# A change to a kernel

A Trainium2 kernel in Tile. Each change is traced through the code before it is run; then its result is given, and at the end why.

## The reference

~~~python
import math
import jax, jax.numpy as jnp
from jax import lax
import numpy as np
D_MODEL = 1024
BATCH = 1
SEQ = 1024
DEPTH = 2
N_MIXERS = 2
N_HEADS = 16
HEAD_DIM = D_MODEL // N_HEADS
CONV_WIDTH = 3
BRANCHES = ((128, 1), (512, 4), (2048, 16))
NUM_BUCKETS = 32
MAX_DISTANCE = 2048
D_FF = ((8 * D_MODEL // 3 + 255) // 256) * 256
EPS = 1e-6
NEG_INF = -1e30
kernel_name = "hybrid_shortconv_dilated_attn_swiglu"
def rms_norm(x, g):
    xf = x.astype(jnp.float32)
    y = xf * lax.rsqrt(jnp.mean(xf * xf, axis=-1, keepdims=True) + EPS)
    return (y * g.astype(jnp.float32)).astype(x.dtype)
def t5_bucket(dist):
    exact = NUM_BUCKETS // 2
    df = jnp.maximum(dist, 1).astype(jnp.float32)
    large = exact + (jnp.log(df / exact) / math.log(MAX_DISTANCE / exact)
                     * (NUM_BUCKETS - exact)).astype(jnp.int32)
    large = jnp.minimum(large, NUM_BUCKETS - 1)
    return jnp.where(dist < exact, dist, large)
def short_conv_mixer(h, w_in, conv_k, w_out):
    b, c, u = jnp.split(h @ w_in, 3, axis=-1)
    y = lax.conv_general_dilated(
        c * u, conv_k[:, None, :].astype(u.dtype),
        window_strides=(1,), padding=[(CONV_WIDTH - 1, 0)],
        dimension_numbers=("NWC", "WIO", "NWC"),
        feature_group_count=D_MODEL)
    return (b * y) @ w_out
def dilated_branch(q, k, v, rel_bias, window, dilation):
    bsz, seq, nh, dh = q.shape
    blk = window // dilation
    L = seq // dilation
    nb = -(-L // blk)
    Lp = nb * blk
    def sub(t):
        t = t.reshape(bsz, L, dilation, nh, dh).transpose(0, 2, 1, 3, 4)
        t = jnp.pad(t, ((0, 0), (0, 0), (0, Lp - L), (0, 0), (0, 0)))
        return t.reshape(bsz, dilation, nb, blk, nh, dh)
    def with_prev(t):
        prev = jnp.pad(t, ((0, 0), (0, 0), (1, 0), (0, 0), (0, 0), (0, 0)))[:, :, :-1]
        return jnp.concatenate([prev, t], axis=3)
    qb = sub(q)
    kk = with_prev(sub(k))
    vv = with_prev(sub(v))
    s = jnp.einsum("brnqhd,brnkhd->brnhqk", qb, kk,
                   preferred_element_type=jnp.float32) * (HEAD_DIM ** -0.5)
    qi = jnp.arange(blk)[:, None]
    ki = jnp.arange(2 * blk)[None, :]
    rel = qi + blk - ki
    band = (rel >= 0) & (rel <= blk)
    valid_start = (jnp.arange(nb)[:, None, None] > 0) | (ki >= blk)[None]
    mask = band[None] & valid_start
    bias = rel_bias[t5_bucket(jnp.clip(rel, 0) * dilation)]
    s = s + bias.transpose(2, 0, 1).astype(jnp.float32)
    s = jnp.where(mask[:, None], s, NEG_INF)
    lse = jax.nn.logsumexp(s, axis=-1)
    p = jnp.exp(s - lse[..., None])
    o = jnp.einsum("brnhqk,brnkhd->brnqhd", p.astype(v.dtype), vv,
                   preferred_element_type=jnp.float32)
    o = o.reshape(bsz, dilation, Lp, nh, dh)[:, :, :L]
    o = o.transpose(0, 2, 1, 3, 4).reshape(bsz, seq, nh, dh)
    lse = lse.transpose(0, 1, 2, 4, 3).reshape(bsz, dilation, Lp, nh)[:, :, :L]
    lse = lse.transpose(0, 2, 1, 3).reshape(bsz, seq, nh)
    return o, lse
def dilated_attention_mixer(h, w_qkv, w_out, rel_bias):
    bsz, seq, _ = h.shape
    qkv = (h @ w_qkv).reshape(bsz, seq, 3, N_HEADS, HEAD_DIM)
    q, k, v = qkv[:, :, 0], qkv[:, :, 1], qkv[:, :, 2]
    outs, lses = [], []
    for window, dilation in BRANCHES:
        o, l = dilated_branch(q, k, v, rel_bias, window, dilation)
        outs.append(o)
        lses.append(l)
    alpha = jax.nn.softmax(jnp.stack(lses, axis=0), axis=0)
    o = jnp.sum(alpha[..., None] * jnp.stack(outs, axis=0), axis=0)
    return o.reshape(bsz, seq, D_MODEL).astype(h.dtype) @ w_out
def swiglu(h, w_gate, w_up, w_down):
    return (jax.nn.silu(h @ w_gate) * (h @ w_up)) @ w_down
def setup_inputs(seed: int = 0) -> dict:
    key = jax.random.key(seed)
    ks = jax.random.split(key, 14)
    n_conv = (DEPTH + 1) // 2
    n_attn = DEPTH // 2
    f32 = jnp.float32
    nrm = lambda k, shape, scale: jax.random.normal(k, shape, f32) * scale
    return {
        "x": nrm(ks[0], (BATCH, SEQ, D_MODEL), 1.0),
        "mix_norm": 1.0 + nrm(ks[1], (DEPTH, D_MODEL), 0.05),
        "ffn_norm": 1.0 + nrm(ks[2], (DEPTH, D_MODEL), 0.05),
        "final_norm": 1.0 + nrm(ks[3], (D_MODEL,), 0.05),
        "conv_w_in": nrm(ks[4], (n_conv, D_MODEL, 3 * D_MODEL), D_MODEL ** -0.5),
        "conv_kernel": nrm(ks[5], (n_conv, CONV_WIDTH, D_MODEL), CONV_WIDTH ** -0.5),
        "conv_w_out": nrm(ks[6], (n_conv, D_MODEL, D_MODEL), D_MODEL ** -0.5),
        "attn_w_qkv": nrm(ks[7], (n_attn, D_MODEL, 3 * D_MODEL), D_MODEL ** -0.5),
        "attn_w_out": nrm(ks[8], (n_attn, D_MODEL, D_MODEL), D_MODEL ** -0.5),
        "rel_bias": nrm(ks[9], (NUM_BUCKETS, N_HEADS), 0.2),
        "ffn_w_gate": nrm(ks[10], (DEPTH, D_MODEL, D_FF), D_MODEL ** -0.5),
        "ffn_w_up": nrm(ks[11], (DEPTH, D_MODEL, D_FF), D_MODEL ** -0.5),
        "ffn_w_down": nrm(ks[12], (DEPTH, D_FF, D_MODEL), D_FF ** -0.5),
    }
def reference(x, mix_norm, ffn_norm, final_norm, conv_w_in, conv_kernel, conv_w_out,
              attn_w_qkv, attn_w_out, rel_bias, ffn_w_gate, ffn_w_up, ffn_w_down):
    for i in range(DEPTH):
        h = rms_norm(x, mix_norm[i])
        j = i // N_MIXERS
        if i % N_MIXERS == 0:
            x = x + short_conv_mixer(h, conv_w_in[j], conv_kernel[j], conv_w_out[j])
        else:
            x = x + dilated_attention_mixer(h, attn_w_qkv[j], attn_w_out[j], rel_bias)
        h = rms_norm(x, ffn_norm[i])
        x = x + swiglu(h, ffn_w_gate[i], ffn_w_up[i], ffn_w_down[i])
    return rms_norm(x, final_norm)
_drawn_inputs = setup_inputs
def setup_inputs(seed=0):
    import zlib
    import numpy as np
    out = dict(_drawn_inputs(seed))
    spreads = {}
    factors = {'rel_bias': 3.245}
    for name, (base, spread) in spreads.items():
        noise = np.random.default_rng([zlib.crc32(name.encode()), seed]).standard_normal(out[name].shape)
        drawn = base * np.exp(spread * noise) if base else spread * noise
        out[name] = __import__('jax').numpy.asarray(drawn.astype(out[name].dtype))
    for name, factor in factors.items():
        out[name] = (out[name] * factor).astype(out[name].dtype)
    return out
~~~

## The kernel

This version passes the check below. Parts that the changes do not touch are left out, as marked.

~~~python
import math
from contextlib import ExitStack
import numpy as np
import concourse.bass as bass
import concourse.tile as tile
from concourse import bass_isa, mybir
from concourse._compat import with_exitstack
F32 = mybir.dt.float32
F32R = mybir.dt.float32r
AF = mybir.ActivationFunctionType
ALU = mybir.AluOpType
PSUM = bass.MemoryType.PSUM
DRAM = bass.MemoryType.DRAM
S = 1024
D = 1024
DF = 2816
H = 16
KT = D // 128
FT = DF // 128
HALF = 512
NPAIR = H // 2
EPS = 1e-6
NEG = -1e30
NBUCKET = 32
MAXDIST = 2048
CH = 3
NSP = 9
WINOGRAD = (1, 2, 6, 5, 7, 3, 4)
DOWN = [f for c in range(0, NSP, CH) for a in range(2) for f in range(2 * c + a, 2 * (c + CH), 2)]
DOWN += range(2 * NSP, FT)
PAGES = 41
SOFT = 4
# ... lines 33 to 40 left out
NG = G3 + 64
def t5_bucket(dist):
    exact = NBUCKET // 2
    df = np.maximum(dist, 1).astype(np.float32)
    large = exact + (np.log(df / np.float32(exact)) / np.float32(math.log(MAXDIST / exact))
                     * np.float32(NBUCKET - exact)).astype(np.int32)
    return np.where(dist < exact, dist, np.minimum(large, NBUCKET - 1))
def bucket_rows():
    oh = np.zeros((NBUCKET + 1, NG), np.float32)
    def put(col, steps, dilation, ok):
        oh[t5_bucket(np.array(steps * dilation))[()] if ok else NBUCKET, col] = 1.0
    for f in range(N1):
        e, a = f // A1 - 15, f % A1 - 7
# ... lines 54 to 56 left out
        e, a = f // A2 - 3, f % A2 - 31
        d = 4 * a + e
        put(G0 + N2 - 1 - f, d, 4, 0 <= d <= 128)
    for a in range(64):
        put(G3 + 63 - a, a, 16, True)
    return oh
def view(t, off, dims):
    return bass.AP(tensor=t.tensor, offset=t.offset + off, ap=[t.ap[0]] + [list(d) for d in dims])
@with_exitstack
def trunk(ctx: ExitStack, tc: tile.TileContext, x, gains_in, cwi, ck, cwo, wqkv, wo, relb,
          wg, wu, wd, oneh, ident, out):
    nc = tc.nc
    consts = ctx.enter_context(tc.tile_pool(name="consts", bufs=1))
    pages = ctx.enter_context(tc.tile_pool(name="pages", bufs=1))
    psum = ctx.enter_context(tc.tile_pool(name="psum", bufs=8, space=PSUM))
    dram = ctx.enter_context(tc.tile_pool(name="dram", bufs=1, space=DRAM))
    ctx.enter_context(tc.manual_schedule())
    def page(name, dt=F32):
        return pages.tile([128, 1024], dt, name=name, tag="page", bufs=PAGES)
    scope = {}
    def half_page(name, dt=F32):
        return scope["pool"].tile([128, 512], dt, name=name, tag="half", bufs=scope["halves"])
    def bank():
        return psum.tile([128, 512], F32, name="bank", tag="bank")
    def half(h):
        return slice(h * HALF, (h + 1) * HALF)
    gains = consts.tile([128, 5, KT], F32)
    taps = consts.tile([128, KT, 3], F32)
    ones = consts.tile([128, 128], F32)
    eye = consts.tile([128, 128], F32)
    eps = consts.tile([128, 1], F32)
    zcol = consts.tile([128, 2, 1], F32)
    def split(src, dst=None):
        w = src.shape[1]
        if dst is None:
            if w <= HALF:
                t = page("w", F32R)
                dst = t[:, :w], t[:, HALF:HALF + w]
            else:
                dst = page("w_hi", F32R)[:, :w], page("w_lo", F32R)[:, :w]
        hi, lo = dst
        nc.scalar.activation(hi, src, AF.Copy)
        nc.vector.tensor_tensor(out=lo, in0=src, in1=hi, op=ALU.subtract)
        return hi, lo
    raw_src, raw_tile, raw_state = [], {}, [0]
    ops, made, op_state = [], {}, [0, 0]
    def load_raw(upto):
        while raw_state[0] < min(upto + 1, len(raw_src)):
            i = raw_state[0]
            raw_tile[i] = page("raw")
            nc.sync.dma_start(raw_tile[i][:, :raw_src[i].shape[1]], raw_src[i])
            raw_state[0] += 1
    def get_raw(i, ahead=2):
        load_raw(i + ahead)
        return raw_tile[i]
    def ensure(upto):
        while op_state[0] < min(upto + 1, len(ops)):
            made[op_state[0]] = ops[op_state[0]][1]()
            op_state[0] += 1
    def take(key, ahead=1):
        i = op_state[1]
        assert ops[i][0] == key, (ops[i][0], key)
        ensure(i + ahead)
        op_state[1] += 1
        return made.pop(i)
    def add_slab(key, src):
        i = len(raw_src)
        raw_src.append(src)
        ops.append((key, lambda: split(get_raw(i)[:, :src.shape[1]])))
    def add_pair(u, src0, src1, eng, ahead):
        i = len(raw_src)
        raw_src.extend((src0, src1))
        t = {}
        w = src0.shape[1] // 2
        def combo(a, b, op):
            c = half_page("combo")[:, :w]
            eng.tensor_tensor(out=c, in0=a, in1=b, op=op)
            return c
        def raw(m, n, h):
            load_raw(i + ahead(m))
            return raw_tile[i + n][:, h * w:h * w + w]
        def s2():
            t["s1"] = combo(raw(6, 1, 0), raw(6, 1, 1), ALU.add)
            t["s2"] = combo(t["s1"], raw(6, 0, 0), ALU.subtract)
            return split(t["s2"])
        make = {
            1: lambda: split(raw(1, 0, 0)), 2: lambda: split(raw(2, 0, 1)),
            6: s2, 5: lambda: split(t.pop("s1")),
            7: lambda: split(combo(raw(7, 0, 0), raw(7, 1, 0), ALU.subtract)), 4: lambda: split(raw(4, 1, 1)),
            3: lambda: split(combo(raw(3, 0, 1), t.pop("s2"), ALU.subtract)),
        }
        return {m: (("m", u, m), f) for m, f in make.items()}
    for j in range(KT):
        for part in (1, 2, 0):
            add_slab(("ci", j, part), cwi[part * KT + j])
        if j in (4, KT - 1):
            g = j // 5
            for n in range(KT):
                add_slab(("co", g, n), cwo[n][:, g * 512:(g + 1) * 512])
    def ffn_order():
        order = [(0, 1), (1, 1), (0, 2), (1, 2), (2, 1), (2, 2), (0, 6), (0, 7), (0, 5), (0, 4), (0, 3),
                 (1, 6), (1, 5), (1, 7), (2, 6), (1, 4), (1, 3), (2, 5), (2, 7), (3, 1), (3, 2), (2, 4), (2, 3)]
        for u in range(3, FT - 1):
            order += [(u, 6), (u, 5), (u, 7), (u + 1, 1), (u + 1, 2)]
            if u < FT - 2:
                order += [(u, 4), (u, 3)]
        u = FT - 1
        return order + [(u, 6), (u - 1, 4), (u, 5), (u, 7), (u - 1, 3), (u, 4), (u, 3)]
    def ffn_slabs(i):
        units = []
        for u in range(FT):
            w = (wg, wu)[u % 2][i]
            units.append(add_pair((i, u), w[u - u % 2], w[u - u % 2 + 1], nc.vector,
                                  lambda m, u=u: 1 if u < 2 else 3))
        ops.extend(units[u][m] for u, m in ffn_order())
        for c in range(0, NSP, CH):
            cols = slice(c * 256, (c + CH) * 256)
            for n in range(0, KT, 4):
                two = [add_pair((i, c, n + b), wd[i, n + b][:, cols], wd[i, n + b + 1][:, cols],
                                nc.gpsimd,
                                lambda m, b=b: (3, 3, 6, 6, 4, 4, 5)[m - 1] - b) for b in (0, 2)]
                ops.extend(t[m] for m in WINOGRAD for t in two)
        for n in range(KT):
            add_slab(("d", i, n), wd[i, n][:, NSP * 256:])
    ffn_slabs(0)
    for p in range(NPAIR):
        for part in (1, 0, 2):
            add_slab(("qkv", p, part), wqkv[part * KT + p])
    for g in range(2):
        for n in range(KT):
            add_slab(("ao", g, n), wo[n][:, g * 512:(g + 1) * 512])
    ffn_slabs(1)
    def product(w, ks, acts, banks):
        whi, wlo = w
        n = len(ks)
        for i, k in enumerate(ks):
            ahi, alo = acts[k]
            a = slice(i * 128, (i + 1) * 128)
            first, last = i == 0, i == n - 1
            for (c0, c1), b in banks.items():
                s = slice(c0, c1)
                b = b[:, :c1 - c0]
                nc.tensor.matmul(b, whi[:, a], ahi[:, s], start=first, stop=False)
                nc.tensor.matmul(b, whi[:, a], alo[:, s], start=False, stop=False)
                nc.tensor.matmul(b, wlo[:, a], ahi[:, s], start=False, stop=last)
            yield
    def run(*gens):
        for _ in zip(*gens):
            pass
        for g in gens:
            for _ in g:
                pass
    HALVES = ((0, HALF), (HALF, S))
    def two_banks():
        return {c: bank() for c in HALVES}
    def both(w, ks, acts):
        banks = two_banks()
        run(product(w, ks, acts, banks))
        return banks
    X = [None] * KT
    class Norm:
        def __init__(self, gi):
            self.g = gi
            self.h = {}
            self.acc = self.rstd = None
        def gain(self, k):
            return gains[:, self.g, k:k + 1]
        def square(self, k, c0=0, c1=S, eng=nc.vector):
            s = slice(c0, c1)
            if self.acc is None:
                self.acc = page("acc")
                self.rstd = page("rstd")
            if k == 0:
                nc.scalar.activation(self.acc[:, s], X[k][:, s], AF.Square)
            else:
                sq = page("sq")
                nc.scalar.activation(sq[:, s], X[k][:, s], AF.Square)
                eng.tensor_tensor(out=self.acc[:, s], in0=self.acc[:, s], in1=sq[:, s], op=ALU.add)
        def add(self, k):
            hi, lo = page("h_hi", F32R), page("h_lo", F32R)
            nc.scalar.activation(hi, X[k], AF.Identity, scale=self.gain(k))
            nc.vector.scalar_tensor_tensor(lo, X[k], self.gain(k), hi, op0=ALU.mult, op1=ALU.subtract)
            self.h[k] = (hi, lo)
            self.square(k)
        def stats(self, c0, c1):
            w = c1 - c0
            nt = w // 128
            b = bank()
            for t in range(nt):
                nc.tensor.matmul(b[:, t:t + 1], self.acc[:, c0 + 128 * t:c0 + 128 * t + 128], ones[:, 0:1],
                                 start=True, stop=True)
            r = consts.tile([128, KT], F32, name="r", tag="r", bufs=2)
            nc.scalar.activation(r[:, :nt], b[:, :nt], AF.Sqrt, scale=1.0 / D, bias=eps)
            nc.vector.reciprocal(r[:, :nt], r[:, :nt])
            diags = []
            for p0 in range(0, nt, 4):
                n = min(4, nt - p0)
                diag = half_page("diag")
                nc.vector.tensor_tensor(out=view(diag, 0, [[128, n], [1, 128]]),
                                        in0=view(eye, 0, [[0, n], [1, 128]]),
                                        in1=view(r, p0, [[1, n], [0, 128]]), op=ALU.mult)
                diags.append((c0 + 128 * p0, 128 * n, diag))
            yield
# ... lines 260 to 263 left out
    def add_to_x(n, banks):
        for (c0, c1), b in banks.items():
            nc.vector.tensor_tensor(out=X[n][:, c0:c1], in0=X[n][:, c0:c1], in1=b[:, :c1 - c0], op=ALU.add)
    tables = dram.tile([H, G3], F32, name="tables")
    def bias_tables():
        rel = consts.tile([NBUCKET + 1, H], F32, name="rel")
# ... lines 270 to 287 left out
        nc.vector.tensor_tensor(out=d, in0=b2, in1=b3, op=ALU.min)
        nc.vector.tensor_tensor(out=d, in0=d, in1=m, op=ALU.subtract)
        nc.scalar.activation(d, d, AF.Exp)
        nc.scalar.activation(d, d, AF.Ln, bias=1.0)
        nc.vector.tensor_tensor(out=b2, in0=m, in1=d, op=ALU.add)
        nc.gpsimd.dma_start(tables[:, 0:G0], t[0][:H, :G0])
        nc.gpsimd.dma_start(tables[:, G0:G3], t[1][:H, :N2])
    def conv(norm, group1):
        tab = bias_tables()
        z = {}
        for j in range(KT):
            groups = [page("groups") for h in range(2)]
            if j == 0:
# ... lines 301 to 307 left out
                for c in HALVES:
                    run(product(w, range(KT), norm.h, {c: pb[c]}))
                    run(stats)
            else:
                pc = both(take(("ci", j, 1)), range(KT), norm.h)
                pu = both(take(("ci", j, 2)), range(KT), norm.h)
            for h, k in enumerate(HALVES):
# ... lines 315 to 320 left out
                nc.gpsimd.tensor_copy(pad(groups[h], 1, 31), pad(groups[h], 512, 31))
                nc.gpsimd.tensor_copy(pad(groups[h], 0, 1), pad(groups[0], 543, 1) if h else zcol)
            ys = []
            for h in range(2):
                y = half_page("y")
                tap = lambda w: groups[h][:, 32 * w:32 * w + 512]
                nc.vector.tensor_scalar(y, tap(0), taps[:, j, 0:1], None, op0=ALU.mult)
                nc.vector.scalar_tensor_tensor(y, tap(1), taps[:, j, 1:2], y, op0=ALU.mult, op1=ALU.add)
                nc.vector.scalar_tensor_tensor(y, tap(2), taps[:, j, 2:3], y, op0=ALU.mult, op1=ALU.add)
                ys.append(y)
            if j:
# ... lines 332 to 346 left out
    def load_x(*ns):
        for n in ns:
            X[n] = page("x")
            nc.sync.dma_start(X[n], spill[n])
    class Swiglu:
        def __init__(self, i, norm):
            self.i, self.norm = i, norm
            self.b = {m: [None] * 4 for m in range(1, 8)}
            self.f, self.xg, self.xd = {}, {}, {}
        def scaled(self, n, h, t, x=None):
            rstd = self.norm.rstd[:, half(h)]
            if x is None:
                nc.vector.scalar_tensor_tensor(t, X[n][:, half(h)], self.norm.gain(n), rstd, op0=ALU.mult, op1=ALU.mult)
            else:
                nc.vector.tensor_tensor(out=t, in0=x, in1=rstd, op=ALU.mult)
            return t
        def hi(self, m, k, t, eng=nc.vector):
            p = page("b", F32R)
            self.b[m][k] = p[:, :HALF], p[:, HALF:]
            nc.scalar.activation(p[:, :HALF], t, AF.Copy)
            return lambda: eng.tensor_tensor(out=p[:, HALF:], in0=t, in1=p[:, :HALF], op=ALU.subtract)
        def first_half(self):
            lo = None
            for k in range(KT):
                t = self.scaled(k, 0, half_page("hcol"))
                if k < 4:
                    self.f[k] = t
                nxt = self.hi(1 + k // 4, k % 4, t)
                if lo:
                    lo()
                lo = nxt
                yield
            lo()
        def gained(self, n):
            t = X[n][:, half(0)]
            nc.scalar.activation(t, X[n][:, half(1)], AF.Identity, scale=self.norm.gain(n))
            self.xg[n] = t
            if n >= 4:
                self.xd[n - 4] = X[n - 4][:, half(1)]
                eng = nc.vector if n == KT - 1 else nc.gpsimd
                eng.tensor_tensor(out=self.xd[n - 4], in0=t, in1=self.xg[n - 4], op=ALU.subtract)
        def second_half(self):
            tt = lambda eng, out, a, b, op: eng.tensor_tensor(out=out, in0=a, in1=b, op=op)
            lo = lambda: None
            rstd = self.norm.rstd[:, half(1)]
            t2s = []
            for k in range(4):
                tt(nc.vector, self.xd[k], self.xd[k], rstd, ALU.mult)
                t2 = X[4 + k][:, half(1)]
                t2s.append(t2)
                tt(nc.vector, t2, self.xd[k], self.f[k], ALU.add)
                nxt = self.hi(6, k, t2)
                lo()
                lo = nxt
                if k == 1:
                    yield
            lo()
            yield
            los = [self.hi(7, k, self.xd[k]) for k in range(4)]
            for f in los:
                f()
            for k in range(4):
                tt(nc.gpsimd, self.xg[k], self.xg[k], rstd, ALU.mult)
            for k in range(4):
                tt(nc.gpsimd, self.xg[4 + k], self.xg[4 + k], rstd, ALU.mult)
                hi, lo = self.b[2][k]
                tt(nc.gpsimd, t2s[k], hi, t2s[k], ALU.subtract)
                tt(nc.gpsimd, t2s[k], t2s[k], lo, ALU.add)
            yield
            lo = lambda: None
            for k in range(4):
                tt(nc.vector, self.xg[k], self.xg[k], self.f[k], ALU.subtract)
                nxt = self.hi(5, k, self.xg[k])
                lo()
                lo = nxt
            lo()
            yield
            los = [self.hi(m, k, t) for k in range(4) for m, t in ((4, t2s[k]), (3, self.xg[4 + k]))]
            for f in los:
                f()
            X[:] = [None] * KT
        def mm(self, u, m, b, start=False, ahead=2):
            hi, lo = take(("m", (self.i,) + u, m), ahead)
            n = len(self.b[m])
            for k, (bhi, blo) in enumerate(self.b[m]):
                a = slice(k * 128, k * 128 + 128)
                nc.tensor.matmul(b, hi[:, a], bhi, start=start and k == 0, stop=False, skip_group_check=True)
                nc.tensor.matmul(b, hi[:, a], blo, start=False, stop=False, skip_group_check=True)
                nc.tensor.matmul(b, lo[:, a], bhi, start=False, stop=k == n - 1, skip_group_check=True)
        def hidden(self, filled):
            st, gate, quads = {}, {}, {}
            def out(u, c, v):
                if u % 2 == 0:
                    g = half_page("gate") if v.tensor.name in banks else v
                    nc.scalar.activation(g, v, AF.Silu)
                    gate[c] = g
                    return
                g = gate.pop(c)
                nc.vector.tensor_tensor(out=g, in0=v, in1=g, op=ALU.mult)
                if u // 2 >= NSP:
                    nc.gpsimd.dma_start(hid_dram[self.i][u - 1 + c[0]][:, half(c[1])], g)
                    return
                quads[c] = g
                if c != (0, 1):
                    m = {(0, 0): 1, (1, 0): 2, (1, 1): 3}[c]
                    nc.gpsimd.dma_start(part_dram[self.i][u // 2, m], g)
                    return
                t = {m: half_page("hsum") for m in (4, 5, 6, 7)}
                for m, a, b, op in ((5, quads[0, 1], quads[0, 0], ALU.subtract),
                                    (7, quads[1, 1], quads[0, 1], ALU.subtract),
                                    (6, t[7], quads[0, 0], ALU.add), (4, quads[1, 0], t[6], ALU.subtract)):
                    nc.gpsimd.tensor_tensor(out=t[m], in0=a, in1=b, op=op)
                for m in t:
                    nc.gpsimd.dma_start(part_dram[self.i][u // 2, m], t[m])
            def save(b):
                t = half_page("part")
                nc.scalar.activation(t, b, AF.Copy)
                return t
            def add(t, b):
                nc.vector.tensor_tensor(out=t, in0=t, in1=b, op=ALU.add)
                return t
            banks = set()
            def new_bank():
                b = bank()
                banks.add(b.tensor.name)
                return b
            for n, (u, m) in enumerate(ffn_order()):
                d = st.setdefault(u, {})
                if m == 1:
                    d["p"] = new_bank()
                    self.mm((u,), 1, d["p"], True)
                    d["u1"] = save(d["p"])
                elif m == 2:
                    q = new_bank()
                    self.mm((u,), 2, q, True)
                    d["q"] = q
                elif m == 6:
                    self.mm((u,), 6, d["p"])
                    d["u2"] = save(d["p"])
                elif m == 5:
                    d["r"] = new_bank()
                    self.mm((u,), 5, d["r"], True)
                elif m == 7:
                    self.mm((u,), 7, d["p"])
                    d["u3"] = save(d["p"])
                elif m == 4:
                    self.mm((u,), 4, d["p"])
                    out(u, (1, 0), d.pop("p"))
                else:
                    self.mm((u,), 3, d["r"])
                    out(u, (0, 1), add(d.pop("u2"), d.pop("r")))
                if m in (5, 7) and "u3" in d and "r" in d:
                    out(u, (1, 1), add(d.pop("u3"), d["r"]))
                if m == 2 and u > 2 or (u, m) == (0, 5):
                    for x in (u,) if u else (0, 1, 2):
                        out(x, (0, 0), add(st[x].pop("u1"), st[x].pop("q")))
                filled(n)
        def load(self, f, hid):
            t = page("hin")
            nc.sync.dma_start(t, hid_dram[self.i][f])
            hid[f] = split(t)
        def run(self, stats, last_step, after, final=None):
            prep = []
            base = op_state[1]
            def at(u, m):
                return base + ffn_order().index((u, m))
            def filled(n):
                if n == 0:
                    next(stats)
                    last_step()
                    ensure(at(2, 2))
                if n == 1:
                    run(stats)
                    prep.append(self.second_half())
                    next(prep[0])
                    ensure(at(0, 6))
                    next(prep[0])
                    ensure(at(0, 7))
                    next(prep[0])
                if n == 6:
                    next(prep[0])
                    ensure(at(0, 3))
                if n == 7:
                    next(prep[0], None)
                if ffn_order()[n][0] == FT - 1 and n >= at(FT - 1, 2) - base:
                    ensure(base + n + 2)
                    next(feed, None)
                if n == at(FT - 1, 7) - base:
                    load_x(0, 2)
                    ensure(at(FT - 1, 3) + 6)
            feed = self.feed(0)
            self.hidden(filled)
            for c in range(0, NSP, CH):
                self.down(c, 0, feed)
                feed = self.feed(c + CH) if c + CH < NSP else self.feed_last()
                self.down(c, 4, feed)
            ks = range(2 * NSP, FT)
            if final:
                final(("d", self.i), ks, self.hid)
                return
            for n in range(KT):
                add_to_x(n, both(take(("d", self.i, n)), ks, self.hid))
                after(n)
        def feed(self, c):
            tiles = None
            for m in WINOGRAD + (None,):
                new = None
                if m:
                    new = [half_page("hin") for k in range(CH)]
                    for k in range(CH):
                        nc.sync.dma_start(new[k], part_dram[self.i][c + k, m])
                if tiles:
                    lows = [self.hi(last, k, t, nc.gpsimd if c == 0 and k == 2 else nc.vector)
                            for k, t in enumerate(tiles)]
                    for lo in lows:
                        lo()
                tiles, last = new, m
                if m:
                    self.b[m] = [None] * CH
                    yield
        def feed_last(self):
            self.hid = {}
            for f in range(2 * NSP, FT):
                self.load(f, self.hid)
                yield
        def down(self, c, n, feed):
            p, r = {}, {}
            later = {2: (1,), 6: (3,), 5: (4,), 7: (6,), 3: (5,), 4: (7,)}
            def add(n, h, b):
                nc.vector.tensor_tensor(out=X[n][:, half(h)], in0=X[n][:, half(h)], in1=b, op=ALU.add)
            for m in WINOGRAD:
                for k in (n, n + 2):
                    if m == 1:
                        p[k] = bank()
                    if m == 5:
                        r[k] = bank()
                    b = bank() if m == 2 else r[k] if m in (3, 5) else p[k]
                    self.mm((c, k), m, b, m in (1, 2, 5), 4)
                    add(*{1: (k, 0), 2: (k, 0), 6: (k, 1), 5: (k + 1, 1), 7: (k + 1, 1), 3: (k, 1), 4: (k + 1, 0)}[m], b)
                next(feed, None)
                if c == n == 0:
                    load_x(*later.get(m, ()))
    def by_columns(key, ks, acts, pieces, each, between):
        w = {}
        for i, piece in enumerate(pieces):
            for n in range(KT):
                if i == n == 0:
                    w.update({m: take(key + (m,)) for m in range(4)})
                    ensure(op_state[1])
                    banks = {m: {piece: bank()} for m in range(4)}
                    run(*[product(w[m], ks, acts, banks[m]) for m in banks])
                elif i or n > 3:
                    if i == 0:
                        w[n] = take(key + (n,))
                    banks = {n: {piece: bank()}}
                    run(product(w[n], ks, acts, banks[n]))
                add_to_x(n, banks[n])
                each(n, piece)
                between(i, n)
    spill = [dram.tile([128, 1024], F32, name=f"spill{n}") for n in range(KT)]
    part_dram = [{(q, m): dram.tile([128, HALF], F32, name=f"part{i}_{q}_{m}") for q in range(NSP) for m in range(1, 8)}
                 for i in range(2)]
    hid_dram = [[dram.tile([128, 1024], F32, name=f"hid{i}_{f}")
                 for f in range(FT)] for i in range(2)]
    def into_ffn(i, norm):
        sw = Swiglu(i, norm)
        pre = []
        def step(k):
            next(pre[0], None)
            sw.gained(k)
        def group1(key, ks, acts):
            def between(j, n):
                nc.scalar.dma_start(spill[n][:, half(j)], X[n][:, half(j)])
                if j == 0:
                    return
                if n == 1:
                    pre.append(norm.stats(0, HALF))
                    next(pre[0])
                elif n == 2:
                    run(pre.pop())
                    pre.append(sw.first_half())
                elif n > 2:
                    for k in ((0, 1), (2, 3), (4, 5), (6,), ())[n - 3]:
# ... lines 630 to 632 left out
            by_columns((key, 1), ks, acts, HALVES,
                       lambda n, c: norm.square(n, *c, eng=nc.gpsimd if n < KT - 1 else nc.vector), between)
        def last_step():
            step(KT - 1)
            run(pre[0])
        return sw, group1, norm.stats(HALF, S), last_step
    def load_bias(h):
        t = scope["pool"].tile([128, L1 + L2], F32, name="bias", tag="bias", bufs=2)
        base = tables.offset + h * G3
        for r4 in range(4):
            nc.sync.dma_start(t[32 * r4:32 * r4 + 32, 0:L1],
                              bass.AP(tensor=tables.tensor, offset=base + A1 * r4, ap=[[4 * A1, 4], [1, 8], [1, L1]]))
        nc.sync.dma_start(t[:, L1:L1 + L2], bass.AP(tensor=tables.tensor, offset=base + G0,
                                                    ap=[[A2, 4], [1, 32], [1, L2]]))
        return t
    odram = [dram.tile([128, 1024], F32, name=f"odram{n}") for n in range(NPAIR)]
    def blk(j):
        return (j // 4) * HALF + (j % 4) * 8
    def attention(norm):
        KS, KB, QS, QLO, VT, VB = {}, {}, {}, {}, {}, {}
        vx = scope["pool"].tile([128, 16, 192], F32, name="vx", tag="vx", bufs=1)
        nc.vector.memset(vx[:, :, 64:128], 1.0)
        in_class = lambda t, off=0: view(t, off, [[32, 4], [128, 4], [1, 32]])
        def class_dst(t, h):
            return view(t, h * HALF, [[128, 4], [32, 4], [1, 32]])
        def to_blocks(dst, src):
            for h in range(2):
                nc.scalar.activation(view(dst, h * HALF, [[128, 4], [8, 16], [1, 8]]),
                                     view(src, h * HALF, [[8, 4], [32, 16], [1, 8]]), AF.Copy)
        parts = {}
        def qkv(p, first=False):
            parts[p] = {}
            held = []
            def evacuate(part, h, b):
# ... lines 667 to 676 left out
                if part == 1:
                    nc.vector.tensor_tensor(out=class_dst(t, 0), in0=in_class(b), in1=in_class(rstd), op=ALU.mult)
                else:
                    nc.vector.scalar_tensor_tensor(t, b, 0.125, rstd, op0=ALU.mult, op1=ALU.mult)
            stats = None
            for part in (1, 0, 2):
                w = take(("qkv", p, part))
                for h in range(2):
                    b = bank()
                    yield from product(w, range(KT), norm.h, {HALVES[h]: b})
                    held.append((part, h, b))
                    if first and (part, h) in ((0, 0), (0, 1)):
                        stats = stats or norm.stats(0, S)
                        next(stats, None)
                    if not first or part == 2 or (part, h) == (0, 1):
                        for e in held:
                            evacuate(*e)
                        held.clear()
                    yield
        def split_kq(p):
# ... lines 697 to 701 left out
            (ka, kb), (qa, qb) = KS[p], QS[p]
            sub = lambda out, a, b: nc.vector.tensor_tensor(out=out, in0=a, in1=b, op=ALU.subtract)
            copy = lambda out, a: nc.scalar.activation(out, a, AF.Copy)
            for h in range(2):
# ... lines 706 to 721 left out
        def transposes(p):
            v, vb = VT.pop(p), VB.pop(p)
            for g in range(4):
                b = bank()
                for i in range(4):
                    u = 4 * g + i
                    src = (vb if u < 8 else v)[:, u % 8 * 128:u % 8 * 128 + 128]
                    nc.tensor.transpose(b[:, i * 128:(i + 1) * 128], src, eye)
                for a in range(2):
                    nc.scalar.activation(vx[:, 4 * g:4 * g + 4, 128 * a:128 * a + 64],
                                         view(b, 64 * a, [[128, 4], [1, 64]]), AF.Copy)
                yield
        def scores(p, a, st):
# ... lines 735 to 740 left out
            def mm(o, k, u, qoff, qdims):
                k = k[:, u * 128:u * 128 + 128]
                nc.tensor.matmul(o, k, view(qs, qoff, qdims), start=True, stop=False)
                nc.tensor.matmul(o, k[part], view(q2, qoff, qdims), start=False, stop=True)
            kd = [[128, 4], [1, 32]]
            for c in range(2):
# ... lines 747 to 750 left out
                for ih in range(2):
                    nc.vector.tensor_tensor(out=view(lf, ih * HALF + 64 * c, [[128, 4], [32, 2], [1, 32]]),
                                            in0=view(b, 128 * ih, [[32, 4], [256, 2], [1, 32]]),
                                            in1=view(bias, L1 + L2 - 1 - 32 * ih, [[-A2, 4], [0, 2], [-1, 32]]),
                                            op=ALU.add)
                yield
            b = bank()
            for r4 in range(4):
                mm(b[:, 128 * r4:128 * r4 + 128], ks, 4 + r4, HALF + r4 * 32, kd)
            nc.vector.tensor_tensor(out=view(lh, 0, [[128, 4], [32, 4], [1, 32]]),
                                    in0=view(b, 0, [[32, 4], [128, 4], [1, 32]]),
                                    in1=view(bias, L1 + L2 - 1, [[-A2, 4], [0, 4], [-1, 32]]), op=ALU.add)
            m = page("m")
            st["m"] = m
            nc.vector.tensor_tensor(out=m[:, HALF:], in0=lf[:, HALF:], in1=lh, op=ALU.max)
            yield
            for j in range(0, 8, 2):
                b = bank()
                for i in range(2):
                    jj = j + i
                    if jj < 7:
                        mm(b[:, 256 * i:256 * i + 256], kb, jj,
                           blk(jj), [[blk(jj + 1) - blk(jj), 2], [32, 16], [1, 8]])
                    else:
                        mm(b[:, 256:384], kb, jj, blk(jj), [[32, 16], [1, 8]])
                nc.vector.tensor_tensor(out=view(ld, blk(j), [[32, 16], [8, 2], [1, 8]]),
                                        in0=view(b, 0, [[8, 16], [256, 2], [1, 8]]),
                                        in1=view(bias, L1 - 1, [[-A1, 16], [0, 2], [-1, 8]]), op=ALU.add)
                n = 2 if j < 6 else 1
                step = blk(j + 2) - blk(j + 1) if n == 2 else 8
                nc.vector.tensor_tensor(out=view(lp, blk(j + 1), [[32, 16], [step, n], [1, 8]]),
                                        in0=view(b, 128, [[8, 16], [256, n], [1, 8]]),
                                        in1=view(bias, L1 - 1 - 8, [[-A1, 16], [0, n], [-1, 8]]), op=ALU.add)
                if j == 2:
                    nc.vector.tensor_tensor(out=m[:, :HALF], in0=lf[:, :HALF], in1=ld[:, :HALF], op=ALU.max)
# ... lines 786 to 794 left out
        def softmax(st):
            lf, lh, ld, lp, mb = (st[n] for n in ("lf", "lh", "ld", "lp", "mb"))
            for dst, m in ((lf, mb), (lh, mb[:, HALF:]), (ld, mb),
                           (view(lp, 8, [[32, 16], [1, 24]]), view(mb, 8, [[32, 16], [1, 24]])),
                           (lp[:, HALF:], mb[:, HALF:])):
                nc.vector.tensor_tensor(out=dst, in0=dst, in1=m, op=ALU.subtract)
                nc.scalar.activation(dst, dst, AF.Exp)
                yield
# ... lines 803 to 807 left out
            def mm(ih, off, dims, u, rhs, first=False, last=False):
                nc.tensor.matmul(view(acc[ih], off, dims), vx[:, u, 64 * a:64 * a + 128], rhs,
                                 start=first, stop=last)
# ... lines 811 to 833 left out
        def finish(p):
            o, z = OZ.pop(p)
            for c in range(0, S, 256):
                q = slice(c, c + 256)
                nc.vector.reciprocal(z[:, q], z[:, q])
                nc.vector.tensor_tensor(out=o[:, q], in0=o[:, q], in1=z[:, q], op=ALU.mult)
                if p == NPAIR - 1 and c % HALF:
                    if c < HALF:
                        acts[p] = page("o_hi", F32R), page("o_lo", F32R)
# ... lines 843 to 848 left out
        def slot(n, dense, ndense, late=0):
            def other(k):
                for _ in range(k):
                    next(dense, None)
            p, a = divmod(n, 2)
            if n < H:
                new = dict(bias=bias.pop(n))
                sc = scores(p, a, new)
            else:
                sc = iter(())
            if n + 1 < H:
                bias[n + 1] = load_bias(n + 1)
            if n:
                q, b = divmod(n - 1, 2)
                if b == 0:
                    OZ[q] = tuple(scope["pool"].tile([128, 1024], F32, name=x, tag=x, bufs=1) for x in "oz")
                old = live.pop(n - 1)
                old.update(o=OZ[q][0], z=OZ[q][1])
                pv = values(q, b, old)
            else:
                pv = iter(())
            extra = iter(())
# ... lines 871 to 879 left out
            run(pv)
            if a == 1 and p + 1 < NPAIR:
                extra = split_kq(p + 1)
            if a == 0 and p:
                extra = finish(p - 1)
            turned = transposes(p) if a == 0 and n < H else iter(())
            left = max(ndense - used, 0)
            for i in range(8):
                next(turned, None)
                if a == 1 or i < FIN0 or i > SOFT:
                    next(extra, None)
                if i == SOFT:
# ... lines 892 to 898 left out
        def load_attended(ps):
            raw = {p: page("oin") for p in ps}
            for p in ps:
                nc.sync.dma_start(raw[p], odram[p])
            return raw
        def split_attended(raw):
            return {p: split(t) for p, t in raw.items()}
        def out_product(g, ps):
            acts = split_attended(load_attended(ps))
            for n in range(KT):
                w = take(("ao", g, n))
                X[n] = page("x")
                nc.sync.dma_start(X[n], spill[n])
                for c in HALVES:
                    b = bank()
                    yield from product(w, ps, acts, {c: b})
                    add_to_x(n, {c: b})
# ... lines 916 to 925 left out
        for p in range(NPAIR):
            last = p == NPAIR - 1
            dense = out_product(0, range(0, 4)) if last else qkv(p + 1)
            slot(2 * p, dense, 22 if last else 27, 7 if last else 0)
            slot(2 * p + 1, dense, 22 if last else 27)
            if not last:
                run(dense)
# ... lines 933 to 949 left out
    with tc.tile_pool(name="first", bufs=1) as scope["pool"]:
# ... lines 951 to 953 left out
        for n in range(KT):
            norm.add(n)
            if n == 1:
                ensure(1)
        sw, group1, *rest = into_ffn(0, Norm(2))
        conv(norm, group1)
        norm = Norm(1)
        sw.run(*rest, norm.add)
    with tc.tile_pool(name="second", bufs=1) as scope["pool"]:
        scope["halves"] = 8
        acts = attention(norm)
    with tc.tile_pool(name="third", bufs=1) as scope["pool"]:
# ... lines 966 to 969 left out
        def final(key, ks, hid):
            pieces = ((0, HALF), (HALF, 768), (768, S))
            def finish(i, ns):
                s = slice(*pieces[i])
                for n in ns:
                    nc.vector.scalar_tensor_tensor(X[n][:, s], X[n][:, s], norm.gain(n), norm.rstd[:, s],
                                                   op0=ALU.mult, op1=ALU.mult)
                    (nc.sync, nc.scalar)[n % 2].dma_start(out[n][:, s], X[n][:, s])
            stats = []
            def between(i, n):
                if i and n == 1:
                    stats.append(norm.stats(*pieces[i - 1]))
                    next(stats[0])
                elif i and n == 2:
                    run(stats.pop())
                elif i and n > 2:
                    finish(i - 1, ((0, 1), (2, 3), (4, 5), (6,), (7,))[n - 3])
            by_columns(key, ks, hid, pieces, lambda n, c: norm.square(n, *c), between)
# ... lines 988 to 990 left out
def layouts(i):
    def tiles(w):
        k, n = w.shape
        return w.reshape(k // 128, 128, n // 128, 128).transpose(2, 1, 0, 3).reshape(n // 128, 128, k)
    def cols(v):
        return v.reshape(-1, KT, 128).transpose(2, 0, 1)
    x = i["x"][0].T.reshape(D, 2, 32, 16).transpose(0, 1, 3, 2).reshape(KT, 128, S)
    gains = np.concatenate([i["mix_norm"], i["ffn_norm"], i["final_norm"][None]], 0)
    return dict(
# ... lines 1000 to 1006 left out
        ffn_w_up=np.stack([tiles(w) for w in i["ffn_w_up"]]),
        ffn_w_down=np.stack([tiles(w).reshape(KT, 128, FT, 128)[:, :, DOWN].reshape(KT, 128, DF) for w in i["ffn_w_down"]]),
        one_hot=bucket_rows(), identity=np.eye(128, dtype=np.float32),
    )
def kernel(**inputs):
# ... lines 1012 to 1015 left out
    for name, a in layouts({k: np.asarray(v) for k, v in inputs.items()}).items():
        arrays[f"in_{name}"] = np.ascontiguousarray(a)
        aps[name] = nc.dram_tensor(f"in_{name}", a.shape, mybir.dt.from_np(a.dtype), kind="ExternalInput").ap()
    out = nc.dram_tensor("out_0", (KT, 128, S), F32, kind="ExternalOutput").ap()
# ... lines 1020 to 1027 left out
~~~

## The check

Each version is built for the chip and then run in the instruction-level simulator with its race detector on. The run must end, and the outputs must be finite and agree with the reference within bounds. A version can fail by a data race, a semaphore race, a deadlock, NaN or inf, wrong values, a read of memory that it has not written, or a refusal by the build. The simulator fills memory that was never written with NaN and refuses most reads of bytes that still belong to an earlier tile. Tile gives a tile its slot at its first write; tiles of one tag take their slots in the order in which the code first writes them, while other ready work may be reordered; a deadlock over slots is found when the kernel is built.

## Change 1, to the kernel above

~~~diff
--- before.py
+++ after.py
@@ -154,9 +154,10 @@
             for n in range(KT):
                 add_slab(("co", g, n), cwo[n][:, g * 512:(g + 1) * 512])
     def ffn_order():
-        order = [(0, 1), (1, 1), (0, 2), (1, 2), (2, 1), (2, 2), (0, 6), (0, 7), (0, 5), (0, 4), (0, 3),
-                 (1, 6), (1, 5), (1, 7), (2, 6), (1, 4), (1, 3), (2, 5), (2, 7), (3, 1), (3, 2), (2, 4), (2, 3)]
-        for u in range(3, FT - 1):
+        order = [(0, 1), (1, 1), (0, 2), (1, 2), (2, 1), (2, 2), (3, 1), (3, 2), (0, 6), (0, 7), (0, 5), (0, 4), (0, 3),
+                 (1, 6), (1, 5), (1, 7), (2, 6), (1, 4), (1, 3), (2, 5), (2, 7), (3, 6), (2, 4), (2, 3),
+                 (3, 5), (3, 7), (4, 1), (4, 2), (3, 4), (3, 3)]
+        for u in range(4, FT - 1):
             order += [(u, 6), (u, 5), (u, 7), (u + 1, 1), (u + 1, 2)]
             if u < FT - 2:
                 order += [(u, 4), (u, 3)]
@@ -497,8 +498,8 @@
                     out(u, (0, 1), add(d.pop("u2"), d.pop("r")))
                 if m in (5, 7) and "u3" in d and "r" in d:
                     out(u, (1, 1), add(d.pop("u3"), d["r"]))
-                if m == 2 and u > 2 or (u, m) == (0, 5):
-                    for x in (u,) if u else (0, 1, 2):
+                if m == 2 and u > 3 or (u, m) in ((0, 6), (0, 5)):
+                    for x in (u,) if u else (0,) if m == 6 else (1, 2, 3):
                         out(x, (0, 0), add(st[x].pop("u1"), st[x].pop("q")))
                 filled(n)
         def load(self, f, hid):
@@ -523,10 +524,10 @@
                     next(prep[0])
                     ensure(at(0, 7))
                     next(prep[0])
-                if n == 6:
+                if n == 8:
                     next(prep[0])
                     ensure(at(0, 3))
-                if n == 7:
+                if n == 9:
                     next(prep[0], None)
                 if ffn_order()[n][0] == FT - 1 and n >= at(FT - 1, 2) - base:
                     ensure(base + n + 2)
~~~

### Trace

1. The diff, in order.
 - `ffn_order`: (3,1),(3,2) move from positions 19 and 20 to 6 and 7, and unit 3's remaining five products are written out. The loop starts at 4. This touches tag `page` (weights and raws), tag `bank`, and tag `half` (u1).
 - `hidden`: q of unit 0 is drained at (0,6), and units 1, 2, 3 at (0,5). From unit 4 on, draining happens at m == 2. This touches the dicts `gate` and `quads`.
 - `run`: two steps of `prep` move from n = 6, 7 to n = 8, 9.

2. Is every product still present once? Unit 3 has 1,2 at 6,7, then 6, then 5,7, then 4,3. Unit 4 has 1,2 in the literal, and the loop at u = 4 starts with (4,6). The last trip, u = 20, omits 4,3, and the tail gives (20,4),(20,3). `ops.extend(units[u][m] for u, m in ffn_order())` and `hidden` use the same list, so the assertion in `take` holds.

3. Are the activations ready? (0,6) is n = 8 and (0,7) is n = 9. `b[6]` and `b[7]` are made at n = 1. `b[5]` is made at n = 8, before (0,5) at 10. `b[4]` and `b[3]` are made at n = 9, before (0,4) at 11 and (0,3) at 12. The moved hooks match the new positions.

4. Do eight PSUM banks suffice? Before (0,6) the tiles are p0, p1, q0, q1, p2, q2, p3, q3, which is eight. The `stats` tiles come at n = 0 and n = 1 and precede the tile of (3,2); part of `stats` is left out, so its last bank is not counted here. At (0,6) the matmuls go into p0, and `out(x, (0, 0), add(st[x].pop("u1"), st[x].pop("q")))` with x = 0 consumes q0. The next `new_bank()` is r0 at (0,5), after that read, so q0's slot can serve it. The same trip drains q1, q2, q3. The conditional `(u,) if u else (0,) if m == 6 else (1, 2, 3)` groups as intended. Each q is popped once: 0 at (0,6), 1–3 at (0,5), 4 and up at m == 2.

5. Do accumulators survive sharing? Each bank tile is a whole 2 KiB bank of 512 fp32, and the first matmul into p, q or r has `start=True`. The Trainium skill's PSUM page says such a matmul clears the written bits of that bank alone, on the quadrants written. The other live p's are in other banks, so their later `start=False` products still add.

6. Pages: does the earlier unit 3 exhaust 41? Pair 3 uses `ahead` 3, so (3,1) loads through pair 4, making ten raw pages instead of eight at n = 1. Around the `b[7]` writes the demand in code order is 8 X, 16 b (m = 1, 2, 6, 7), 10 raws, 8 weights ((0,2),(1,2),(2,1),(2,2),(3,1),(3,2),(0,6),(0,7)) and `rstd`, which is 43. The shortfall of two is covered if mm(0,2) and mm(1,2) free their weight pages. Those matmuls read only `b[2]` and weights already made, write free banks, and run on TensorE, so they are ready work that does not depend on `b[7]`.

7. The second page peak is n = 9. Held: 20 b, X[4..7], 8 raws (pairs 1–4), and weights (0,7),(0,5),(0,4),(0,3), which is 36. X[0..3] were freed by the `b[5]` step. Eight more are wanted for `b[4]` and `b[3]`. Five are free and (0,7) gives a sixth. mm(0,5) gives a seventh without needing these tiles. The subtractions for k = 0, on VectorE, read only X[4] and `b` pages already written, and free X[4]. No circle appears as long as ready work can overtake a waiting write. The margin is gone in code order, so a build deadlock remains possible; the printed lines do not settle how `manual_schedule` treats this.

8. Half pages: one more u1 (unit 3) is alive across (0,6) and (0,7). `scope["halves"]` for the first and third pools is in lines left out, so the total cannot be formed.

9. Are the `gate` entries paired? At (0,6), `out(0,(0,0))` sets `gate[(0,0)]`. At (0,5), x = 1 pops it, x = 2 sets it, x = 3 pops it. For c = (1,1), (1,0) and (0,1), unit 1 pops before unit 2 sets, and unit 3 pops at (3,7), (3,4), (3,3) after (2,7), (2,4), (2,3). Gates pair correctly.

10. Is `quads` paired too? It is one dict for all odd units, keyed only by c: `quads[c] = g`. In the old order unit 1 stores its (0,0) at (0,5), finishes at (1,3), and unit 3 stores its own (0,0) only at (3,2), which comes after (1,3). In the new order, x = 1 at (0,5) stores unit 1's product in `quads[(0,0)]` and sends it to part 1 of index 0. Two trips of the same loop later, x = 3 executes `quads[c] = g` for the same key. Unit 1's tile is no longer reachable.

11. Follow that to the reader. At (1,3), position 18 in the new list, `out(1, (0, 1), …)` builds the sums: `(5, quads[0, 1], quads[0, 0], ALU.subtract)` and `(6, t[7], quads[0, 0], ALU.add)`, then part 4 as `quads[1, 0]` minus t[6]. `quads[0,1]`, `[1,1]` and `[1,0]` belong to unit 1, but `quads[0,0]` is unit 3's hidden product. Parts 4, 5 and 6 at index 0 are therefore mixed between two blocks of hidden features. Part 7 does not use it and is right.

12. Does anything repair or mask it? `feed(0)` reads `part_dram[self.i][c + k, m]` with k = 0 for every m, and `down` multiplies these parts into X. The Winograd identities cancel only if the same (0,0) block appears in parts 1, 4, 5 and 6. Part 1 is unit 1's, so the difference between units 3 and 1 remains. Unit 3's own sums at (3,3) use its own (0,0), since unit 5 writes it only at (5,2). Both FFN layers are affected. The substituted tile is written and ordered by Tile's dependencies, so neither a race nor NaN follows.

13. Forecast. The certain fault is the overwritten `quads[(0,0)]`: finite numbers, but one index of nine carries wrong sums in both layers, an error of the size of the hidden values. It occurs on every schedule. The rival is a page-slot deadlock at build from steps 6 and 7, which would be met earlier but is only possible, because the pages wanted can be freed by work that is ready. Wrong values are the likelier first failure.

Verdict before the run: it gives wrong values (chance of passing: 3 in 100).

### Result

The version gave wrong values.

~~~text
output 0 (1, 1024, 1024): relative error 1.663e-01 (under 2e-2 is asked for); farthest at (0, 4, 941): 0.5437864065170288 for -0.7022270560264587
~~~

## Trying a fix

Steps 10 and 11 found this fault: relative error 1.663e-01 on output 0 fits unit 3's `quads[c] = g` replacing unit 1's (0, 0) tile before (1, 3). The repair must separate the entries by unit, leaving the earlier drain of four q banks in place.

~~~diff
--- before.py
+++ after.py
@@ -448,5 +448,6 @@
                     nc.gpsimd.dma_start(hid_dram[self.i][u - 1 + c[0]][:, half(c[1])], g)
                     return
-                quads[c] = g
+                quad = quads.setdefault(u, {})
+                quad[c] = g
                 if c != (0, 1):
                     m = {(0, 0): 1, (1, 0): 2, (1, 1): 3}[c]
@@ -454,7 +455,7 @@
                     return
                 t = {m: half_page("hsum") for m in (4, 5, 6, 7)}
-                for m, a, b, op in ((5, quads[0, 1], quads[0, 0], ALU.subtract),
-                                    (7, quads[1, 1], quads[0, 1], ALU.subtract),
-                                    (6, t[7], quads[0, 0], ALU.add), (4, quads[1, 0], t[6], ALU.subtract)):
+                for m, a, b, op in ((5, quad[0, 1], quad[0, 0], ALU.subtract),
+                                    (7, quad[1, 1], quad[0, 1], ALU.subtract),
+                                    (6, t[7], quad[0, 0], ALU.add), (4, quad[1, 0], t[6], ALU.subtract)):
                     nc.gpsimd.tensor_tensor(out=t[m], in0=a, in1=b, op=op)
                 for m in t:
~~~

Each odd unit with u // 2 below NSP now builds its four sums from its own products, and `gate` already pairs correctly. Unit 1's (0, 0) tile lives until (1, 3) again, as in the kernel before the change. Unit 3's product reuses unit 2's gate tile, which was held across that point anyway, so the count of half pages there should not exceed the original's. A deadlock on half pages through the longer lifetime remains a small risk, because the pool size is left out. Chance of passing: 90 in 100.

The patched version passed the check.

The run confirms that the one-dictionary-per-unit patch brings the outputs within bounds and that the build finds no deadlock on half pages; a chip run was not made. The patch cures the fault, adds no order, and keeps the whole of the change. Its two hunks form one edit and were tested together. `gate` is still keyed by `c` alone: it pairs correctly in this order, but another reordering could break it the same way.

## Why change 1 failed

The rule is the code's own: two values alive at once need two keys, because the instruction is built on whichever tile the dictionary names at that moment. Before the change, the order protected these lines: unit 3's (0,0) was stored at `(3, 2)`, position 20, after unit 1's last read at `(1, 3)`, position 16. The built instructions name the wrong operand, so a chip would compute the same wrong sums (not run).

The trace in hindsight. The forecast was right. Step 10 decided it, and step 11 carried it to the reader at `(1, 3)`; both hold.

The recount agrees with position 18 for `(1, 3)`, 43 pages wanted in step 6, and 36 held in step 7 before eight more.

The result settles the doubt of steps 6 and 7: the build found no deadlock. The patched version leaves that page demand unchanged, and it passed.

Step 4's `stats` bank and step 8's half pages rested on left-out lines, as the trace said; neither stopped a run.

To carry over. When a change reorders a software pipeline so that two units overlap, check every Python dictionary that carries tiles between steps: its key must distinguish the values that are alive in it at once, since dependency tracking follows the tile actually named.
